# A change to a kernel

A Trainium2 kernel in raw Bass. Each change is traced through the code before it is run; then its result is given, and at the end why.

## The inputs

From the reference program:

~~~python
D_MODEL = 1024
BATCH = 1
SEQ = 256
DEPTH = 2
DEC_BATCH = 1
DEC_SEQ = 512
PAST_LEN = 128
N_MIXERS = 2
D_FF = 2816
FFN_RESIDUAL_WEIGHT = 0.5
CONV_WIDTH = 31
CONV_HALF = CONV_WIDTH // 2
N_HEADS = 8
QK_NOPE_DIM = 128
QK_ROPE_DIM = 64
V_HEAD_DIM = 128
Q_LORA_RANK = 384
KV_LORA_RANK = 256
ROPE_THETA = 10000.0
Q_BLOCK = 128
NORM_EPS = 1e-6
kernel_name = 'hybrid_conformer_mla_encoder'
_drawn_inputs = setup_inputs
def setup_inputs(seed: int = 0) -> dict:
    key = jax.random.key(seed)
    ks = iter(jax.random.split(key, 64))
    def w(shape, fan_in):
        return jax.random.normal(next(ks), shape, jnp.float32) * fan_in ** -0.5
    def g(n):
        return 1.0 + 0.01 * jax.random.normal(next(ks), (n,), jnp.float32)
    def b(n):
        return 0.01 * jax.random.normal(next(ks), (n,), jnp.float32)
    p = {}
    p['x_prompt'] = jax.random.normal(next(ks), (BATCH, SEQ, D_MODEL), jnp.float32)
    p['x_sample'] = jax.random.normal(next(ks), (DEC_BATCH, DEC_SEQ, D_MODEL), jnp.float32)
    def add_ffn(prefix):
        p[prefix + '_pre_g'] = g(D_MODEL)
        p[prefix + '_w_gate'] = w((D_MODEL, D_FF), D_MODEL)
        p[prefix + '_w_up'] = w((D_MODEL, D_FF), D_MODEL)
        p[prefix + '_w_down'] = w((D_FF, D_MODEL), D_FF)
        p[prefix + '_post_g'] = g(D_MODEL)
    add_ffn('l0_ffn1')
    p['l0_mix_pre_g'] = g(D_MODEL)
    p['l0_conv_w_pw1'] = w((D_MODEL, 2 * D_MODEL), D_MODEL)
    p['l0_conv_b_pw1'] = b(2 * D_MODEL)
    p['l0_conv_w_dw'] = w((CONV_WIDTH, D_MODEL), CONV_WIDTH)
    p['l0_conv_b_dw'] = b(D_MODEL)
    p['l0_conv_ln_g'] = g(D_MODEL)
    p['l0_conv_ln_b'] = b(D_MODEL)
    p['l0_conv_w_pw2'] = w((D_MODEL, D_MODEL), D_MODEL)
    p['l0_conv_b_pw2'] = b(D_MODEL)
    p['l0_mix_post_g'] = g(D_MODEL)
    add_ffn('l0_ffn2')
    add_ffn('l1_ffn1')
    p['l1_mix_pre_g'] = g(D_MODEL)
    p['l1_mla_w_dq'] = w((D_MODEL, Q_LORA_RANK), D_MODEL)
    p['l1_mla_q_norm_g'] = g(Q_LORA_RANK)
    p['l1_mla_w_uq'] = w((Q_LORA_RANK, N_HEADS * (QK_NOPE_DIM + QK_ROPE_DIM)), Q_LORA_RANK)
    p['l1_mla_w_dkv'] = w((D_MODEL, KV_LORA_RANK + QK_ROPE_DIM), D_MODEL)
    p['l1_mla_kv_norm_g'] = g(KV_LORA_RANK)
    p['l1_mla_w_uk'] = w((KV_LORA_RANK, N_HEADS * QK_NOPE_DIM), KV_LORA_RANK)
    p['l1_mla_w_uv'] = w((KV_LORA_RANK, N_HEADS * V_HEAD_DIM), KV_LORA_RANK)
    p['l1_mla_w_o'] = w((N_HEADS * V_HEAD_DIM, D_MODEL), N_HEADS * V_HEAD_DIM)
    p['l1_mix_post_g'] = g(D_MODEL)
    add_ffn('l1_ffn2')
    return p
def setup_inputs(seed=0):
    import zlib
    import numpy as np
    out = dict(_drawn_inputs(seed))
    spreads = {}
    factors = {'l0_ffn1_pre_g': 7.749,
     'l0_ffn1_post_g': 8.0,
     'l0_mix_pre_g': 7.321,
     'l0_conv_b_pw1': 4.33,
     'l0_conv_ln_g': 5.233,
     'l0_conv_ln_b': 4.063,
     'l0_mix_post_g': 7.168,
     'l0_ffn2_pre_g': 8.0,
     'l0_ffn2_post_g': 8.0,
     'l1_ffn1_pre_g': 8.0,
     'l1_ffn1_post_g': 8.0,
     'l1_mix_pre_g': 8.0,
     'l1_mla_q_norm_g': 8.0,
     'l1_mla_kv_norm_g': 8.0,
     'l1_mix_post_g': 64.0,
     'l1_ffn2_pre_g': 64.0,
     'l1_ffn2_post_g': 64.0,
     'l0_conv_b_dw': 4.219,
     'l0_conv_b_pw2': 3.575}
    for name, (base, spread) in spreads.items():
        noise = np.random.default_rng([zlib.crc32(name.encode()), seed]).standard_normal(out[name].shape)
        drawn = base * np.exp(spread * noise) if base else spread * noise
        out[name] = __import__('jax').numpy.asarray(drawn.astype(out[name].dtype))
    for name, factor in factors.items():
        out[name] = (out[name] * factor).astype(out[name].dtype)
    return out
~~~

## The kernel

This version passes the check below. Parts that the changes do not touch are left out, as marked.

~~~python
from contextlib import ExitStack
from itertools import count
import concourse.bass as bass
from concourse import mybir
F32 = mybir.dt.float32
F32R = mybir.dt.float32r
I32 = mybir.dt.int32
ALU = mybir.AluOpType
ACT = mybir.ActivationFunctionType
AX_X = mybir.AxisListType.X
P = 128
D_MODEL = 1024
KT = D_MODEL // P
D_FF = 2816
PROMPT, SAMPLE = 256, 512
TOK = PROMPT + SAMPLE
TILES = TOK // P
HALF = TOK // 2
WIDE = 512
EPS = 1e-6
SUBS = ("ffn", "conv", "ffn", "ffn", "mla", "ffn")
CHUNKS = D_FF // P
FFN_BLOCKS = ((0, 4), (4, 2), (6, 4), (10, 4), (14, 4), (18, 4))
PLAIN = 4
MIXED = (6, 10, 14)
# ... lines 26 to 29 left out
CHAINED_CHUNKS, SPREAD_CHUNKS = (0, 1, 2, 4, 6), (3, 5, 7)
# ... lines 31 to 34 left out
PRODUCTS = [sum(POOL_TAPS[:c]) for c in range(CHAINS + 1)]
# ... lines 36 to 53 left out
NOPE, ROPE, VDIM = 128, 64, 128
# ... lines 55 to 70 left out
RING = 8
MLA_SLOTS = (0, 1, 2, 3, 4, 5, 6, 7, 0, 1, 2, 3, 0, 1, 2, 3, 0, 1, 2, 4, 5, 6, 7)
DQ, LATENT_W = 0, 4
QN_UNIT, KV_UNIT = (3, 9, 11, 13), (8, 10, 12, 14)
UNIT0, SLOT, LOADED, UNIT, SUM_NO = [], [], [], {}, {}
MIX_NO, AUX = {}, set()
FIRST_TURN = (1, 0, 0, 1, 0, 0)
def place_units():
    for b, kind in enumerate(SUBS):
        UNIT0.append(len(SLOT))
        free, turn = [list(range(4)), list(range(4, 8))], FIRST_TURN[b]
        def group(names, loaded=4, after=(0, 1, 2, 3)):
            slots = free[turn % 2]
            for i, name in enumerate(names):
                UNIT[name] = len(SLOT)
                SLOT.append(slots[i])
                LOADED.append(i < loaded)
            free[turn % 2] = [slots[i] for i in after]
            return turn + 1
# ... lines 90 to 92 left out
        elif kind == "conv":
            for i in range(0, 3 * KT, 4):
                turn = group([("conv", i + k) for k in range(4)])
        else:
            for c0, n in FFN_BLOCKS:
                for c in range(c0, c0 + n, 2):
                    if c < PLAIN:
                        turn = group([("column", b, c + k, g) for k in range(2) for g in range(2)])
                    else:
                        for g in range(2):
                            SUM_NO[len(SLOT)] = len(SUM_NO)
# ... lines 104 to 111 stand in the diff
                turn = group([("row", b, c, h) for h in range(2) for c in range(c0, c0 + n, 2)], 4,
                             (0, 1, 2, 3) if n == 4 else (2, 3, 0, 1))
place_units()
UNITS = len(SLOT)
LOADS = [sum(SLOT[i] == SLOT[u] and LOADED[i] for i in range(u + 1)) for u in range(UNITS)]
# ... lines 117 to 134 left out
    _col += _n
VECS = _col
PRE_ROW, POST_ROW, PW2_ROW, Q_ROW, KV_ROW, ROWS = 0, 6, 12, 13, 14, 15
# ... lines 138 to 147 stand in the diff
             (2, "l"), (2, "s"), (3, "p"), (2, "p"), (4, "h"), (4, "l"), (4, "s"), (4, "p")]
SUMS_BEHIND = {2: (0,), 3: (1, 2), 4: (3, 4, 5), 5: (6, 7, 8), 6: (9, 10, 11), 9: (12,), 12: (13,), 15: (14,), 18: (15,)}
SUMS_READY = {i: SUM_STEPS.index((i, "p")) + 1 for i in range(1, 5)}
THREE_PARTS = (1, 1, 0)
LAST_BANKS = (4, 5, 0, 1, 4, 5, 0, 1, 2, 3, 4, 5)
def out_bank(b, last, j):
# ... lines 154 to 159 left out
class Plan:
# ... lines 161 to 164 left out
        self.mix = {}
        self.pairs, self.lows = {}, [0]
# ... lines 167 to 176 left out
    def add(self, us, *step):
        self.steps.append(step)
        self.clock += us
    def free(self, unit, *event):
        self.freed[unit] = event
        self.free_at[unit] = self.clock
    def weights(self, ahead=7.0, until=None):
        while self.task < len(TASKS):
# ... lines 185 to 187 left out
            if until is None and u >= self.limit:
                break
            if until is None:
                first = max([i for i in (*SUM_NO, *MIX_NO) if i <= u], default=-9)
                need = range(u, u + 4) if kind in ("sums", "mix_sums") else (() if u < first + 4 else (u,))
                if any(before(i) is not None and (before(i) not in self.free_at or self.clock < self.free_at[before(i)]
# ... lines 194 to 201 stand in the diff
def block_start(c):
    return max(s for s, _ in FFN_BLOCKS if s <= c)
# ... lines 204 to 210 stand in the diff
    s = Plan()
    def up(b, c, half, middle=()):
        q = s.q[b, c, half]
        s.weights(until=column_unit(b, c) + 1)
        for part in range(2):
            s.add(4.15, "up", b, c, half, part, q)
# ... lines 217 to 223 left out
        for c, half in order:
            s.q[b, c, half] = len(s.q)
    def down(b, n, t, h, j):
        c0, nc = blocks(b)[n]
        d = len(s.d)
        s.d[b, n, t, h] = d
        ffn, last = SUBS[b] == "ffn", n == len(blocks(b)) - 1
# ... lines 231 to 241 left out
        s.pairs[b, c, g] = m
# ... lines 243 to 253 left out
    def mixes(b, n):
        c0 = FFN_BLOCKS[n][0]
        for i, (_, w, *_) in enumerate(MIXES):
            u = UNIT["mix", b, c0, w]
            for t in range(3):
                d = len(s.d)
                s.d[b, n, i, t] = d
                s.weights(until=u)
# ... lines 262 to 270 stand in the diff
        if not more:
            for t in range(TILES + 1):
                if t >= 1:
# ... lines 274 to 307 left out
    def turn(b, t):
# ... lines 309 to 311 left out
    def convolution(b):
# ... lines 313 to 315 left out
        def splits(**until):
            nonlocal pool
            before_ = s.split
# ... lines 319 to 392 left out
    def opening(b, order):
        for i, (c, half) in enumerate(order):
            middle = []
            if i == 0 and b == 0:
                middle = [("pre", 0, 3), ("enter", 4), ("pre", 0, 4), ("enter", 5), ("pre", 0, 5)]
            if SUBS[b] == "conv" and i == 1:
                middle = [("turn", b, 4), ("up_middle", b, c, half, s.q[b, c, half]), ("turn", b, 5)]
            if SUBS[b] == "ffn" and i == 3:
                middle = [("turn", b, 5)] + [("spill", b, 5)] * (b > 0)
# ... lines 402 to 412 left out
    for b, kind in enumerate(SUBS):
# ... lines 414 to 425 left out
        if kind == "ffn":
            first = [(c, half) for half in range(2) for c in range(PLAIN)]
            number_ups(b, first)
            opening(b, first)
            for n, (c0, nc) in enumerate(FFN_BLOCKS):
                for c in range(max(c0, PLAIN), c0 + nc, 2):
# ... lines 432 to 438 stand in the diff
                    for h in range(2):
                        for t in range(TILES):
                            down(b, n, t, h, TILES * h + t)
                            for k in SUMS_BEHIND.get(8 + TILES * h + t, ()) if n == 0 else ():
                                s.add(0, "block_sum", b, k)
            last_down(b)
        elif kind == "conv":
            first = [(c, half) for half in range(2) for c in range(2)]
# ... lines 447 to 557 left out
def trunk(nc, x_in, weights, vectors, rows, rope_in, spread_in, bias_in, ident_in, y_out, x_kept):
    work = plan()
    with ExitStack() as ctx:
        place, spot = [(nc.sbuf_base + 31) // 32 * 32], {}
# ... lines 562 to 568 left out
        def over(name, shape, offset, dt=F32):
            return nc.alloc_sbuf_tensor_at(name, shape, dt, offset=offset)
        def sem(name):
            return ctx.enter_context(nc.semaphore(name))
# ... lines 573 to 575 left out
        hid = sbuf("hid", [P, 2, 4, TOK], F32R)
        w_hi = sbuf("w_hi", [P, RING, D_MODEL], F32R)
        w_stage = sbuf("w_stage", [P, RING, D_MODEL])
# ... lines 579 to 585 left out
        rope = sbuf("rope", [P, TILES, 2, ROPE])
        stat = sbuf("stat", [P, 2, TILES, 8])
        pair = sbuf("pair", [P, 2, 6, 2])
# ... lines 589 to 600 left out
        gates = [act_out[:, 0, 0:HALF], act_out[:, 1, 0:HALF], junk[:, 0:HALF], junk[:, WIDE:WIDE + HALF]]
        assert room >= block_bytes + 3 * HALF * 4, room
        mix_bytes = 2 * 2 * HALF * 4
        mix_at = {"A11": spot["hid"], "A12": spot["hid"] + mix_bytes, "A22": spot["hid"] + 2 * mix_bytes,
                  "S1": spot["hid"] + 3 * mix_bytes, "S2": spot["g_pre"]}
# ... lines 606 to 612 stand in the diff
        cin = over("cin", [P, CIN_SLOTS, D_MODEL], spot["y"])
        co = over("co", [P, KT, TOK], spot["hid"])
        pacc = over("pacc", [P, 2, CONV_OUT], spare)
        spread_w_at = (spare + 2 * CONV_OUT * 4 + 31) // 32 * 32
        spread_w = over("spread_w", [P, 2, SPREAD * GROUP], spread_w_at)
# ... lines 618 to 642 left out
        ps = ctx.enter_context(nc.psum_tensor("ps", [P, 8, WIDE], F32))
        x_loaded = [sem(f"x_loaded{t}") for t in range(TILES)]
        vec_loaded, ident_loaded, rope_loaded = sem("vec_loaded"), sem("ident_loaded"), sem("rope_loaded")
        pre_loaded, post_loaded, lat_g_loaded = sem("pre_loaded"), sem("post_loaded"), sem("lat_g_loaded")
        w_loaded = [sem(f"w_loaded{s}") for s in range(RING)]
        w_rounded, w_split = sem("w_rounded"), sem("w_split")
        up_full, act_done, prod_done, h_hi, up_done = (
            sem(n) for n in ("up_full", "act_done", "prod_done", "h_hi", "up_done"))
        out_full, y_done, y_sq, y_gain, x_done, x_sq = (
            sem(n) for n in ("out_full", "y_done", "y_sq", "y_gain", "x_done", "x_sq"))
        xn_ready, turn_full, turn_hi, turn_done = (
            sem(n) for n in ("xn_ready", "turn_full", "turn_hi", "turn_done"))
        newton = sem("newton")
        pair_full, pair_first, pair_sum, gate_done, pair_prod, pair_hi, pair_done = (sem(n) for n in (
# ... lines 657 to 662 stand in the diff
        spread_loaded = [sem(f"spread_loaded{g}") for g in range(GROUPS)]
        sent = [sem(f"sent{g}") for g in range(GROUPS)]
        brought = [sem(f"brought{c}") for c in SPREAD_CHUNKS]
        ln_full, ln_stat, ln_xh, ln_back, ln_act, ln_hi, ln_done = (
            sem(n) for n in ("ln_full", "ln_stat", "ln_xh", "ln_back", "ln_act", "ln_hi", "ln_done"))
        lat_full, lat_sq, rope_part, lat_done = (
            sem(n) for n in ("lat_full", "lat_sq", "rope_part", "lat_done"))
        lat_turn_full, lat_hi, lat_turned = sem("lat_turn_full"), sem("lat_hi"), sem("lat_turned")
        blanks, blank_ready = sem("blanks"), sem("blank_ready")
        rq_full, rq_done, rq_turn_full, qr_hi, qr_done = (
            sem(n) for n in ("rq_full", "rq_done", "rq_turn_full", "qr_hi", "qr_done"))
        proj_full, proj_hi, proj_done = sem("proj_full"), sem("proj_hi"), sem("proj_done")
# ... lines 675 to 678 left out
        def cols(half):
            return slice(half * HALF, (half + 1) * HALF)
# ... lines 681 to 695 left out
        def sum_parts(b, i, part):
            def block(n, j):
# ... lines 698 to 701 left out
            hi, lo = raw_sums[i][:, 0], raw_sums[i][:, 1]
            if part == "h":
                return lo, block(one, 0), block(two, 0), op
            if part == "l":
                return hi, block(one, 1), block(two, 1), op
            if part == "s":
                return lo, lo, hi, ALU.add
            return sums[i][:, 1], lo, sums[i][:, 0].bitcast(F32), ALU.subtract
        def sum_group(u):
# ... lines 711 to 718 stand in the diff
            return c - max(s for s, _ in FFN_BLOCKS if s <= c)
        def wait_free(engine, u):
            if before(u) is None:
                return
            what, n = work.freed[before(u)]
            if what == "up":
                engine.wait_ge(up_full, n)
            elif what == "out":
                engine.wait_ge(out_full, n)
            elif what == "pair":
                engine.wait_ge(pair_full, n)
            elif what == "latent":
                engine.wait_ge(lat_full, n)
# ... lines 732 to 738 stand in the diff
            return xn[rows_, i, h + 1, cols_] if h + 1 < HEADS else qr7[i][rows_, cols_]
        def keys_of(h, i):
            return last_kn[:, i, :] if h == HEADS - 1 else kn[:, h % 2, i, :]
# ... lines 742 to 772 left out
        block = ctx.enter_context(nc.Block())
        @block.sync
        def _(sp):
# ... lines 776 to 822 left out
            load(6)
            load(7)
            for u in [i for i in range(RING, UNITS) if LOADED[i]]:
# ... lines 826 to 832 stand in the diff
                        if b > 0:
                            sp.wait_ge(y_gain, TILES * b)
                        row(g_post[:, :], POST_ROW + b, post_loaded)
                    if u == middle and kind != "mla" and b + 1 < len(SUBS):
                        sp.wait_ge(xn_ready, TILES * (b + 1))
                        row(g_pre[:, :], PRE_ROW + b + 1, pre_loaded)
                if u == UNIT0[1] + 12:
                    sp.wait_ge(pair_done, work.lows[(CHUNKS - PLAIN) // 2])
# ... lines 841 to 843 left out
                if u == UNIT0[2]:
                    sp.wait_ge(y_done, work.out_start[1] + 2 * TILES)
# ... lines 846 to 887 left out
        def _(pool):
            done = [0, 0]
            for kind, *at in work.steps:
# ... lines 891 to 905 left out
                elif kind == "split":
                    u, = at
                    s = SLOT[u]
                    if u > UNIT0[4]:
# ... lines 910 to 917 stand in the diff
                                       ALU.subtract).then_inc(w_split, 1)
                elif kind == "sums":
                    u, = at
                    n, (b1, b2, t12, t4) = 4 * SUM_NO[u], [w_stage[:, SLOT[u + i], :] for i in range(4)]
                    for i in range(2):
                        pool.wait_ge(w_loaded[SLOT[u + i]], 16 * LOADS[u + i])
                        wait_free(pool, u + 2 + i)
                    pool.tensor_tensor(t12[:, 0:WIDE], b2[:, 0:WIDE], b1[:, 0:WIDE], ALU.subtract).then_inc(w_sum, 1)
                    pool.wait_ge(w_sum, n + 1)
                    pool.tensor_tensor(t12[:, WIDE:], b2[:, WIDE:], t12[:, 0:WIDE], ALU.subtract).then_inc(w_sum, 1)
                    pool.tensor_tensor(b2[:, 0:WIDE], b2[:, WIDE:], b2[:, 0:WIDE], ALU.subtract).then_inc(w_sum, 1)
                    pool.wait_ge(w_sum, n + 2)
                    pool.tensor_tensor(t4[:, 0:WIDE], b1[:, WIDE:], t12[:, WIDE:], ALU.subtract).then_inc(w_sum, 1)
# ... lines 931 to 962 left out
        def _(pe):
# ... lines 964 to 993 left out
            def up_middle(b, c, half, q):
                for k in range(4, 6):
                    for g in range(2):
                        mm3(ps[:, 2 * (q % 2) + g, 0:HALF], unit(column_unit(b, c) + g, k * P, P), both(xn, k, cols(half)),
                            False, False)
            def winograd(b, c, g, i, m):
                u, (a, w) = UNIT["pair", b, c, g, 0], PRODUCTS7[i]
# ... lines 1001 to 1006 stand in the diff
                if i < 3 and g == 0 and c == block_start(c) and block_start(c - 1) in MIXED:
                    last = FFN_BLOCKS.index((block_start(c - 1), 4))
                    pe.wait_ge(y_done, work.d[b, last, len(MIXES) - 1, i] + 1)
                if i == 3:
                    pe.wait_ge(pair_first, m + 1)
                elif i == 5 and g:
                    pe.wait_ge(*((pair_prod, 4 * (m // 2) + 1) if mixed(c) else (pair_done, work.lows[m // 2] + 1)))
# ... lines 1014 to 1019 left out
            def down(b, n, t, h, j, d):
                c0, nc_ = blocks(b)[n]
                last = n == len(blocks(b)) - 1
# ... lines 1023 to 1044 left out
                for k in range(nc_):
                    if SUBS[b] == "mla" and (t, h) == (0, 0):
                        pe.wait_ge(w_split, SPLITS[row_unit(b, c0 + k)])
                    if SUBS[b] == "ffn" and t in (0, 3) and h == 0:
                        if n == 0:
                            pe.wait_ge(up_done, work.q[b, k, t // 3] + 1)
                        elif k % 2 == 0:
                            pe.wait_ge(pair_done, work.lows[work.pairs[b, c0 + k, 1] // 2] + (3 if t == 0 else 4))
# ... lines 1053 to 1056 left out
                    mm = mm3(ps[:, out_bank(b, last, j), :], src, w, k == 0, k == nc_ - 1)
                mm.then_inc(out_full, 1)
            def mix_product(b, n, i, t, d):
                c0 = FFN_BLOCKS[n][0]
                no, p = mix_no(b, c0), work.pairs[b, c0 + 2, 1] // 2
                a, w, banks, first, _, _ = MIXES[i]
# ... lines 1063 to 1081 stand in the diff
                pe.wait_ge(xn_ready, no + 1)
                for i in range(2):
                    if t in (2, 4) and b > 0:
                        pe.wait_ge(y_done, work.out_end[b - 1] - (2 if t == 2 else 0))
                    elif t in (0, 1) and no > 0:
                        pe.wait_ge(turn_done, 2 * (no - 1) + i + 1)
                    elif t in (3, 5):
                        pe.wait_ge(turn_done, 2 * (no - 2) + i + 1)
# ... lines 1090 to 1286 left out
                elif kind == "value":
                    value(*at)
        @block.scalar
# ... lines 1290 to 1299 stand in the diff
                    act.wait_ge(w_sum, 4 * SUM_NO[first] + (0, 3, 2, 4)[u - first])
                act.activation(w_hi[:, s, 0:n], w_stage[:, s, 0:n], ACT.Copy).then_inc(w_rounded, 1)
            def up(b, c, half, part, q):
                if part == 0:
# ... lines 1304 to 1318 left out
            def winograd(b, c, g, i, m):
                no = m // 2
                if i == 0:
# ... lines 1322 to 1324 left out
                    act.activation(first_p[:, :], ps[:, PAIR_BANKS[g][0], 0:HALF], ACT.Copy).then_inc(pair_first, 1)
                elif i in (2, 4, 5, 6):
                    o = (2, 4, 5, 6).index(i)
                    _, n, chunk, half = PAIR_OUT[o]
                    if g == 0:
                        act.wait_ge(pair_sum, 7 * m + n)
                        act.activation(gates[o], gates[o], ACT.Silu).then_inc(gate_done, 1)
# ... lines 1332 to 1356 stand in the diff
                    act.wait_ge(sum_step, 16 * FFNS.index(b) + n + 1)
                    act.activation(sums[i][:, 0], raw_sums[i][:, 1], ACT.Copy).then_inc(sum_hi, 1)
            def spill(b, t):
                act.wait_ge(xn_ready, norm_no(b, t) + 1)
                act.dma_start(x_kept[toks(t), :], x[:, t, :]).then_inc(spilled, 16)
            def reload(b):
                act.wait_ge(pair_full, 7 * work.pairs[b, CHUNKS - 2, 1] + 4)
# ... lines 1364 to 1390 left out
            def turn(b, t):
# ... lines 1392 to 1403 left out
            def product(c, k):
                n, chunk = PRODUCTS[c] + k, CHAINED_CHUNKS[c]
# ... lines 1406 to 1442 left out
            def proj(h, i):
                no, bank = 6 * h + i, 2 + i % 2
                act.wait_ge(proj_full, no + 1)
                if i < 2:
                    to, src = qn[:, h % 2, 0, cols(i)], ps[:, bank, 0:HALF]
                elif i < 4:
                    to, src = keys_of(h, 0)[:, cols(i - 2)], ps[:, bank, 0:HALF]
                else:
                    t0, nt = (0, 4) if i == 4 else (4, 2)
                    to = values_of(h, 0)[:, t0:t0 + nt, :]
# ... lines 1453 to 1461 left out
            def probs_turn(n):
# ... lines 1463 to 1466 left out
                act.activation(pt[j % 2][0][:, 0:nt, n % 2 * P:(n % 2 + 1) * P], ps[:, 4 + n % 2, 0:nt * P].rearrange(
                    "p (a n) -> p a n", a=nt), ACT.Copy).then_inc(pt_hi, 1)
            def value(j):
                act.wait_ge(pv_full, j + 1)
                q0 = j % 3 * 2 * P
                act.activation(xn[:, 0, j // 3, q0:q0 + 2 * P], ps[:, 6 + j % 2, 0:2 * P], ACT.Copy).then_inc(o_hi, 1)
            vec_waited = False
            for kind, *at in work.steps:
# ... lines 1475 to 1477 left out
                if kind == "split":
                    split(*at)
                elif kind == "up":
# ... lines 1481 to 1490 stand in the diff
                    spill(*at)
                elif kind == "reload":
                    reload(*at)
# ... lines 1494 to 1526 left out
        def _(dve):
# ... lines 1528 to 1578 left out
            def take(b, c, half, q):
                c0 = max(s for s, _ in FFN_BLOCKS if s <= c)
                up_ps = ps[:, 2 * (q % 2) + 1, 0:HALF]
                dve.wait_ge(act_done, q + 1)
                dve.tensor_tensor(up_ps, act_out[:, q % 2, 0:HALF], up_ps, ALU.mult).then_inc(prod_done, 1)
# ... lines 1584 to 1589 stand in the diff
                    return ps[:, PAIR_BANKS[g][k % 3], 0:HALF]
                def summed(out, other):
                    dve.tensor_tensor(out, bank(i), other[:, :], ALU.add).then_inc(pair_sum, 1)
                def out_of(o):
                    return bank(PAIR_OUT[o][0]) if g else gates[o]
                def times_gate(o):
# ... lines 1596 to 1610 stand in the diff
                        dve.wait_ge(pair_hi, work.lows[no] + o + 1)
                        dve.tensor_tensor(hid[:, 1, at_, cols(half)], out_of(o), hid[:, 0, at_, cols(half)].bitcast(F32),
                                          ALU.subtract).then_inc(pair_done, 1)
                if i == 6:
                    low(2)
# ... lines 1616 to 1620 left out
                elif i == 2:
                    if g == 0:
                        dve.wait_ge(pair_prod, 4 * no)
# ... lines 1624 to 1629 left out
                elif i == 4:
                    dve.wait_ge(pair_sum, 7 * m + 3)
                    summed(first_p[:, :], r_sum)
                    summed(out_of(1), u_sum)
                    times_gate(1)
                elif i == 5:
# ... lines 1636 to 1697 stand in the diff
            def block_sum(b, n):
                i, part = SUM_STEPS[n]
                f = FFNS.index(b)
                if (i, part) == (4, "h"):
# ... lines 1702 to 1706 left out
                if part == "p":
                    dve.wait_ge(sum_hi, 4 * f + [k for k, p in SUM_STEPS if p == "s"].index(i) + 1)
                out, one, two, op = sum_parts(b, i, part)
                dve.tensor_tensor(out, one, two, op).then_inc(sum_step, 1)
            def down(b, n, t, h, j, d):
                last = n == len(blocks(b)) - 1
# ... lines 1713 to 1917 left out
            def proj(h, i):
                no, bank = 6 * h + i, 2 + i % 2
                dve.wait_ge(proj_hi, no + 1)
                if i < 2:
                    to, src = [qn[:, h % 2, j, cols(i)] for j in range(2)], ps[:, bank, 0:HALF]
                elif i < 4:
                    to, src = [keys_of(h, j)[:, cols(i - 2)] for j in range(2)], ps[:, bank, 0:HALF]
                else:
                    t0, nt = (0, 4) if i == 4 else (4, 2)
                    to = [values_of(h, j)[:, t0:t0 + nt, :] for j in range(2)]
# ... lines 1928 to 1942 left out
            def probs_turn(n):
                nt, j = Q_KEYS[n % 6][1] // P, n // 2
                dve.wait_ge(pt_hi, n + 1)
                to = [pt[j % 2][i][:, 0:nt, n % 2 * P:(n % 2 + 1) * P] for i in range(2)]
# ... lines 1947 to 1954 left out
            for kind, *at in work.steps:
# ... lines 1956 to 1967 left out
                elif kind == "mix_sums":
                    mix_sums(*at)
                elif kind == "mix_sum":
# ... lines 1971 to 1978 stand in the diff
                    post(*at)
                elif kind == "root":
                    root(*at)
# ... lines 1982 to 2021 left out
def kernel(**inputs):
# ... lines 2023 to 2041 left out
    for kind, pre in WEIGHT_SETS:
        if kind == "ffn":
            gate, up, down = (a[pre + n] for n in ("w_gate", "w_up", "w_down"))
            for c0, n in FFN_BLOCKS:
                for c in range(c0, c0 + n, 2):
                    for part, k in ((gate, 0), (up, 0), (gate, 1), (up, 1)) if c < PLAIN else (
                            (gate, 0), (gate, 1), (up, 0), (up, 1)):
                        columns(part, c + k)
                if c0 in MIXED:
                    def quarter(name):
# ... lines 2052 to 2058 stand in the diff
                    for c in range(c0, c0 + n, 2):
                        put(np.concatenate([down[k * P:(k + 1) * P, h * WIDE:(h + 1) * WIDE] for k in (c, c + 1)], 1))
        elif kind == "conv":
# ... lines 2062 to 2100 left out
        c0 = SPREAD_CHUNKS[g // PHASES] * P + g % PHASES * GROUP
# ... lines 2102 to 2116 left out
    rope = np.stack([np.concatenate([cos, cos], 1), np.concatenate([-sin, sin], 1)], 1)
    rope = rope.reshape(TILES, P, 2, ROPE).transpose(1, 0, 2, 3)
# ... lines 2119 to 2131 left out
~~~

## The check

Each version is built for the chip and then run in the instruction-level simulator with its race detector on. The run must end, and the outputs must be finite and agree with the reference within bounds. A version can fail by a data race, a semaphore race, a deadlock, NaN or inf, wrong values, a read of memory that it has not written, or a refusal by the build. The simulator fills memory that was never written with NaN and refuses most reads of bytes that still belong to an earlier tile.

## Change 1, to the kernel above

~~~diff
--- before.py
+++ after.py
@@ -104,8 +104,8 @@
                             turn = group([("pair", b, c, g, k) for k in range(4)], 2, (0, 2, 3, 1))
                 if c0 in MIXED:
                     MIX_NO[len(SLOT)] = len(MIX_NO)
-                    AUX.add(len(SLOT) + 3)
-                    turn = group([("mix", b, c0, w) for w in ("B11", "B21", "T2", "B12")], 4, (3, 0, 1, 2))
+                    AUX.add(len(SLOT))
+                    turn = group([("mix", b, c0, w) for w in ("B12", "B21", "B11", "T2")])
                     MIX_NO[len(SLOT)] = len(MIX_NO)
                     turn = group([("mix", b, c0, w) for w in ("T1", "T3", "B22", "T4")])
                     continue
@@ -138,10 +138,11 @@
 PRODUCTS7 = (("A11", "B11"), ("S2", "T2"), ("A12", "B21"), ("S3", "T3"), ("S1", "T1"), ("A22", "T4"), ("S4", "B22"))
 PAIR_UNIT = {"B11": (0, 0), "B21": (0, 1), "T3": (1, 0), "B22": (1, 1), "T1": (2, 0), "T2": (2, 1), "T4": (3, 0)}
 PAIR_BANKS = ((0, 1, 2), (3, 6, 7))
-MIXES = (("A11", "B11", (0, 1, 2), True, 0, 0), ("A12", "B21", (4, 5, 4), True, 0, 0),
+MIXES = (("A12", "B21", (0, 1, 2), True, 0, 0), ("A11", "B11", (0, 1, 2), True, 0, 0),
          ("S2", "T2", (0, 1, 2), False, 0, 1), ("S1", "T1", (3, 6, 7), True, 3, 1),
          ("S3", "T3", (0, 1, 2), False, 3, 1), ("S4", "B22", (3, 6, 7), False, 0, 1),
          ("A22", "T4", (0, 1, 2), False, 3, 0))
+MIX_SUMS_BEHIND = {(0, 0): (1,), (0, 1): (2,), (0, 2): (3,), (1, 0): (4,), (2, 0): (5,)}
 MIX_BLOCKS = ("A21", "A12", "A11", "A22")
 PAIR_OUT = ((2, 2, 0, 1), (4, 5, 1, 0), (5, 6, 0, 0), (6, 7, 1, 1))
 SUM_STEPS = [(1, "h"), (1, "l"), (1, "s"), (3, "h"), (3, "l"), (3, "s"), (1, "p"), (2, "h"),
@@ -194,8 +195,8 @@
                                                   + (ahead if LOADED[i] else 0.0)) for i in need):
                     break
             self.add(0.0, kind, u)
-            if kind == "mix_sums" and u + 3 in AUX:
-                self.free(u + 3, "mix", 3 * MIX_NO[u] + 2)
+            if kind == "mix_sums" and u in AUX:
+                self.free(u, "mix", MIX_NO[u] + 1)
             self.task += 1
             if until is None:
                 break
@@ -204,7 +205,7 @@
 def mixed(c):
     return block_start(c) in MIXED
 def mix_no(b, c):
-    return MIX_NO[UNIT["mix", b, block_start(c), "B11"]] // 2
+    return MIX_NO[UNIT["mix", b, block_start(c), "B12"]] // 2
 def before(u):
     return max((i for i in range(u) if SLOT[i] == SLOT[u]), default=None)
 def plan():
@@ -262,9 +263,9 @@
                 s.add(1.37, "mix", b, n, i, t, d)
                 if t == 2:
                     s.free(u, "out", d + 1)
+                for part in MIX_SUMS_BEHIND.get((i, t), ()):
+                    s.add(0, "mix_sum", b, c0 + 2, part)
                 s.weights()
-            if i < 2:
-                s.add(0, "late_sum", b, n, i)
     def last_down(b):
         n = len(blocks(b)) - 1
         more = b + 1 < len(SUBS)
@@ -432,7 +433,8 @@
                     for g in range(2):
                         products(b, c, g)
                     if mixed(c):
-                        s.add(0, "mix_sum", b, c)
+                        for part in range(4) if c == c0 else (0,):
+                            s.add(0, "mix_sum", b, c, part)
                 if mixed(c0):
                     mixes(b, n)
                 elif n < len(FFN_BLOCKS) - 1:
@@ -606,7 +608,7 @@
         mix = {n: over(f"mix_{n}", [P, 2, 2, HALF], at, F32R) for n, at in mix_at.items()}
         raw_mix = {n: over(f"raw_mix_{n}", [P, 2, 2, HALF], at) for n, at in mix_at.items()}
         mix["S3"], mix["S4"] = mix["A11"], mix["A12"]
-        raw_a21 = over("raw_a21", [P, 2, HALF], spot["rope"])
+        raw_s3 = over("raw_s3", [P, 2, HALF], spot["rope"])
         raw_s4 = [over("raw_s4", [P, HALF], spot["g_pre"] + mix_bytes), r_sum]
         y_gained = over("y_gained", [P, D_MODEL], spot["xn"])
         blank = over("blank", [P, 2 * P], spot["hid"])
@@ -657,6 +659,7 @@
             "pair_full", "pair_first", "pair_sum", "gate_done", "pair_prod", "pair_hi", "pair_done"))
         sum_step, sum_hi, w_sum, spilled = (sem(n) for n in ("sum_step", "sum_hi", "w_sum", "spilled"))
         mix_w, mix_raw, mix_hi, mix_lo = (sem(n) for n in ("mix_w", "mix_raw", "mix_hi", "mix_lo"))
+        mix_copied = sem("mix_copied")
         pads, taps_full, tap_done, product_done, pool_added, conv_done = (sem(n) for n in (
             "pads", "taps_full", "tap_done", "product_done", "pool_added", "conv_done"))
         bias_loaded, gathered = sem("bias_loaded"), sem("gathered")
@@ -711,8 +714,8 @@
             return next((i for i in range(u - 3, u + 1) if i in SUM_NO), None)
         def mix_group(u):
             return next((i for i in range(u - 3, u + 1) if i in MIX_NO), None)
-        def mix_sums_done(u):
-            return 3 * MIX_NO[u] + 2 if u + 3 in AUX else 3 * (MIX_NO[u] - 1) + 6
+        def mix_place():
+            return ps[:, 4:6, :].rearrange("p a n -> p (a n)")
         def unit_columns(u):
             return WIDE if sum_group(u) == u - 3 else D_MODEL
         def hid_chunk(c):
@@ -732,7 +735,7 @@
             elif what == "proj":
                 engine.wait_ge(proj_full, n)
             elif what == "mix":
-                engine.wait_ge(mix_w, n)
+                engine.wait_ge(mix_copied, n)
             else:
                 engine.wait_ge(pv_full, n)
         def qr(h, i, rows_, cols_):
@@ -826,7 +829,7 @@
                 for b, kind in enumerate(SUBS):
                     if kind == "conv":
                         continue
-                    middle = UNIT0[b] + KV_UNIT[1] if kind == "mla" else UNIT["pair", b, FFN_BLOCKS[-1][0], 0, 0]
+                    middle = UNIT0[b] + KV_UNIT[1] if kind == "mla" else UNIT["pair", b, CHUNKS - 2, 0, 0]
                     if u == middle:
                         if kind == "ffn":
                             sp.wait_ge(y_done, work.d[b, len(FFN_BLOCKS) - 2, len(MIXES) - 1, 2] + 1)
@@ -910,8 +913,11 @@
                         pool.wait_ge(blanks, done[1])
                     pool.wait_ge(w_rounded, SPLITS[u])
                     n, first = unit_columns(u), sum_group(u)
-                    if mix_group(u) is not None:
-                        pool.wait_ge(mix_w, mix_sums_done(mix_group(u)))
+                    of = mix_group(u)
+                    if of in AUX and u == of + 2:
+                        pool.wait_ge(mix_w, 7 * (MIX_NO[of] // 2) + 1)
+                    elif of is not None and of not in AUX and u == of + 2:
+                        pool.wait_ge(mix_w, 7 * (MIX_NO[of] // 2) + 6)
                     if first is not None:
                         pool.wait_ge(w_sum, 4 * SUM_NO[first] + 4)
                     pool.tensor_tensor(w_lo[:, s, 0:n], w_stage[:, s, 0:n], w_hi[:, s, 0:n].bitcast(F32),
@@ -1001,6 +1007,8 @@
                 unit_, column = PAIR_UNIT[w]
                 if i == 0:
                     pe.wait_ge(*((pair_done, work.lows[m // 2]) if g else (gate_done, 4 * (m // 2))))
+                    if g and mixed(c) and c > block_start(c):
+                        pe.wait_ge(mix_lo, 7 * mix_no(b, c) + 2)
                 pe.wait_ge(w_split, SPLITS[u + (0, 2, 2, 2, 2, 3, 3)[i]])
                 if a[0] == "S":
                     pe.wait_ge(sum_step, 16 * FFNS.index(b) + SUMS_READY[int(a[1])])
@@ -1063,19 +1071,16 @@
                 u = UNIT["mix", b, c0, w]
                 if t == 0:
                     pe.wait_ge(w_split, SPLITS[u])
-                    if a in ("A11", "A22"):
-                        pe.wait_ge(pair_done, work.lows[p] + (2 if a == "A11" else 3))
-                    elif a[0] == "S":
-                        pe.wait_ge(mix_lo, 7 * no + {"S2": 3, "S1": 4, "S3": 5, "S4": 7}[a])
-                if i == 1:
-                    pe.wait_ge(y_done, work.d[b, n, 1, 0] + 1 if t == 2 else work.d[b, n, 0, 0])
-                elif i == 3:
-                    pe.wait_ge(pair_prod, 4 * (p + 1))
-                elif i > 1:
-                    pe.wait_ge(y_done, work.d[b, n, {2: 0, 4: 2, 5: 3, 6: 4}[i], t] + 1)
+                    if a[0] == "A":
+                        pe.wait_ge(pair_done, work.lows[p] + {"A12": 1, "A11": 2, "A22": 3}[a])
+                    else:
+                        pe.wait_ge(mix_lo, 7 * no + {"S2": 3, "S1": 4, "S4": 6, "S3": 7}[a])
+                before_ = {1: 0, 2: 1, 4: 2, 5: 3, 6: 4}.get(i)
+                if before_ is not None:
+                    pe.wait_ge(y_done, work.d[b, n, before_, t] + 1)
                 for e in range(2):
                     mm = mm3(ps[:, banks[t], :], [mix[a][:, j, e, toks(t)] for j in range(2)], unit(u, e * WIDE, WIDE),
-                             first and e == 0, e == 1, chained=i != 1)
+                             first and e == 0, e == 1, chained=i > 0)
                 mm.then_inc(out_full, 1)
             def turn(b, t):
                 no = norm_no(b, t)
@@ -1290,10 +1295,10 @@
         def _(act):
             def split(u):
                 s, n, first, of = SLOT[u], unit_columns(u), sum_group(u), mix_group(u)
-                if of is not None and of + 3 in AUX and u == of + 2:
-                    act.wait_ge(mix_w, 3 * MIX_NO[of] + 2)
-                elif of is not None and of + 3 not in AUX and u != of + 2:
-                    act.wait_ge(mix_w, 3 * (MIX_NO[of] - 1) + {0: 3, 1: 4, 3: 6}[u - of])
+                if of in AUX and u == of + 3:
+                    act.wait_ge(mix_w, 7 * (MIX_NO[of] // 2) + 2)
+                elif of is not None and of not in AUX and u != of + 2:
+                    act.wait_ge(mix_w, 7 * (MIX_NO[of] // 2) + {0: 5, 1: 3, 3: 7}[u - of])
                 elif first is None or u == first:
                     act.wait_ge(w_loaded[s], 16 * LOADS[u])
                 else:
@@ -1332,25 +1337,40 @@
                     else:
                         act.wait_ge(pair_prod, 4 * no + o + 1)
                         if not mixed(c):
-                            act.activation(hid[:, 0, hid_chunk(c) + chunk, cols(half)],
-                                           ps[:, PAIR_BANKS[1][i % 3], 0:HALF], ACT.Copy).then_inc(pair_hi, 1)
+                            to = hid[:, 0, hid_chunk(c) + chunk, cols(half)]
                         elif o > 0:
-                            act.activation(mix[MIX_BLOCKS[o]][:, 0, hid_chunk(c) // 2, :], gates[o], ACT.Copy
-                                           ).then_inc(pair_hi, 1)
-            def mix_sum(b, c):
+                            to = mix[MIX_BLOCKS[o]][:, 0, hid_chunk(c) // 2, :]
+                        else:
+                            return
+                        act.activation(to, ps[:, PAIR_BANKS[1][i % 3], 0:HALF], ACT.Copy).then_inc(pair_hi, 1)
+            def mix_sums(u):
+                b12 = u if u in AUX else u + 1
+                act.wait_ge(w_loaded[SLOT[b12]], 16 * LOADS[b12])
+                b, c0 = next((at[1], at[2]) for at, i in UNIT.items() if i == u)
+                n = FFN_BLOCKS.index((c0, 4))
+                if u not in AUX:
+                    act.wait_ge(mix_w, 7 * (MIX_NO[u] // 2) + 2)
+                elif FFN_BLOCKS[n - 1][0] in MIXED:
+                    act.wait_ge(mix_w, 7 * (MIX_NO[u] // 2))
+                else:
+                    act.wait_ge(y_done, work.d[b, n - 1, TILES - 1, 1] + 1)
+                act.activation(mix_place(), w_stage[:, SLOT[b12], :], ACT.Copy).then_inc(mix_copied, 1)
+            def mix_sum(b, c, part):
                 no, e = mix_no(b, c), hid_chunk(c) // 2
-                for k, name in ((2, "S2"), (1, "S1")):
-                    act.wait_ge(mix_raw, 8 * no + 4 * e + k)
-                    act.activation(mix[name][:, 0, e, :], raw_mix[name][:, 1, e, :], ACT.Copy).then_inc(mix_hi, 1)
-            def late_sum(b, n, i):
-                no = mix_no(b, FFN_BLOCKS[n][0])
-                act.wait_ge(out_full, work.d[b, n, i, 2] + 1)
-                act.wait_ge(mix_raw, 8 * no + 8)
-                if i == 0:
-                    act.activation(mix["S3"][:, 0], raw_a21[:, :, :], ACT.Copy).then_inc(mix_hi, 1)
-                else:
-                    for e in range(2):
-                        act.activation(mix["S4"][:, 0, e, :], raw_s4[e][:, :], ACT.Copy).then_inc(mix_hi, 1)
+                if part == 0:
+                    act.wait_ge(mix_raw, 10 * no + 5 * e + 2)
+                    act.activation(mix["S2"][:, 0, e, :], gates[3], ACT.Copy).then_inc(mix_hi, 1)
+                    act.wait_ge(mix_raw, 10 * no + 5 * e + 3)
+                    act.activation(mix["S1"][:, 0, e, :], ps[:, 7, 0:HALF], ACT.Copy).then_inc(mix_hi, 1)
+                elif part > 3:
+                    n = FFN_BLOCKS.index((block_start(c), 4))
+                    act.wait_ge(out_full, work.d[b, n, part - 4, 2] + 1)
+                    act.wait_ge(mix_raw, 10 * no + 10)
+                    if part == 4:
+                        for e in range(2):
+                            act.activation(mix["S4"][:, 0, e, :], raw_s4[e][:, :], ACT.Copy).then_inc(mix_hi, 1)
+                    else:
+                        act.activation(mix["S3"][:, 0], raw_s3[:, :, :], ACT.Copy).then_inc(mix_hi, 1)
             def block_sum(b, n):
                 i, part = SUM_STEPS[n]
                 if part == "s":
@@ -1481,10 +1501,10 @@
                     up(*at)
                 elif kind == "pair":
                     winograd(*at)
+                elif kind == "mix_sums":
+                    mix_sums(*at)
                 elif kind == "mix_sum":
                     mix_sum(*at)
-                elif kind == "late_sum":
-                    late_sum(*at)
                 elif kind == "block_sum":
                     block_sum(*at)
                 elif kind == "spill":
@@ -1584,6 +1604,12 @@
                 dve.wait_ge(h_hi, ffn_no(b, q) + 1)
                 dve.tensor_tensor(hid[:, 1, c - c0, cols(half)], up_ps, hid[:, 0, c - c0, cols(half)].bitcast(F32),
                                   ALU.subtract).then_inc(up_done, 1)
+            def mixed_low(b, c, o):
+                no, e = work.pairs[b, c, 1] // 2, hid_chunk(c) // 2
+                block = mix[MIX_BLOCKS[o]]
+                dve.wait_ge(pair_hi, work.lows[no] + o)
+                dve.tensor_tensor(block[:, 1, e, :], ps[:, PAIR_BANKS[1][(4, 5, 6)[o - 1] % 3], 0:HALF],
+                                  block[:, 0, e, :].bitcast(F32), ALU.subtract).then_inc(pair_done, 1)
             def winograd(b, c, g, i, m):
                 no = m // 2
                 def bank(k):
@@ -1596,15 +1622,12 @@
                     if g:
                         dve.wait_ge(pair_sum, 7 * m + PAIR_OUT[o][1])
                         dve.wait_ge(gate_done, 4 * no + o + 1)
-                        to = out_of(o) if not mixed(c) else raw_a21[:, hid_chunk(c) // 2, :] if o == 0 else gates[o]
+                        to = gates[0] if mixed(c) and o == 0 else out_of(o)
                         dve.tensor_tensor(to, gates[o], out_of(o), ALU.mult).then_inc(pair_prod, 1)
                 def low(o):
                     if g and mixed(c):
-                        if o > 0:
-                            block, e = mix[MIX_BLOCKS[o]], hid_chunk(c) // 2
-                            dve.wait_ge(pair_hi, work.lows[no] + o)
-                            dve.tensor_tensor(block[:, 1, e, :], gates[o], block[:, 0, e, :].bitcast(F32),
-                                              ALU.subtract).then_inc(pair_done, 1)
+                        if o in (1, 2):
+                            mixed_low(b, c, o)
                     elif g:
                         _, _, chunk, half = PAIR_OUT[o]
                         at_ = hid_chunk(c) + chunk
@@ -1636,62 +1659,74 @@
                     summed(out_of(2), u_sum)
                     times_gate(2)
                     low(1)
+                    if g and mixed(c):
+                        e = hid_chunk(c) // 2
+                        dve.wait_ge(pair_prod, 4 * no + 3)
+                        dve.tensor_tensor(raw_s3[:, e, :], out_of(2), gates[0], ALU.subtract).then_inc(mix_raw, 1)
                 elif i == 6:
                     dve.wait_ge(pair_sum, 7 * m + 4)
                     summed(out_of(3), first_p)
                     times_gate(3)
                     low(3)
             def mix_sums(u):
-                n, slots = 3 * MIX_NO[u], [w_stage[:, SLOT[u + i], :] for i in range(4)]
-                for i in range(4):
+                n, slots = 7 * (MIX_NO[u] // 2), [w_stage[:, SLOT[u + i], :] for i in range(4)]
+                dve.wait_ge(mix_copied, MIX_NO[u] + 1)
+                for i in (2, 3) if u in AUX else (0, 2, 3):
                     dve.wait_ge(w_loaded[SLOT[u + i]], 16 * LOADS[u + i])
-                if u + 3 in AUX:
-                    b11, _, b22, b12 = slots
-                    dve.tensor_tensor(b12, b12, b11, ALU.subtract).then_inc(mix_w, 1)
+                if u in AUX:
+                    _, _, b11, b22 = slots
+                    dve.tensor_tensor(mix_place(), mix_place(), b11, ALU.subtract).then_inc(mix_w, 1)
                     dve.wait_ge(mix_w, n + 1)
-                    dve.tensor_tensor(b22, b22, b12, ALU.subtract).then_inc(mix_w, 1)
+                    dve.tensor_tensor(b22, b22, mix_place(), ALU.subtract).then_inc(mix_w, 1)
                 else:
                     b11, b12, b22, b21 = slots
-                    dve.tensor_tensor(b11, b12, b11, ALU.subtract).then_inc(mix_w, 1)
-                    dve.tensor_tensor(b12, b22, b12, ALU.subtract).then_inc(mix_w, 1)
-                    dve.tensor_tensor(b21, b21, b22, ALU.subtract).then_inc(mix_w, 1)
-                    dve.wait_ge(mix_w, n + 2)
-                    dve.tensor_tensor(b21, b21, b11, ALU.add).then_inc(mix_w, 1)
-            def mix_sum(b, c):
+                    dve.tensor_tensor(b12, b22, mix_place(), ALU.subtract).then_inc(mix_w, 1)
+                    dve.tensor_tensor(mix_place(), mix_place(), b11, ALU.subtract).then_inc(mix_w, 1)
+                    dve.wait_ge(mix_w, n + 4)
+                    dve.tensor_copy(b11, mix_place()).then_inc(mix_w, 1)
+                    dve.tensor_tensor(mix_place(), b22, mix_place(), ALU.subtract).then_inc(mix_w, 1)
+                    dve.wait_ge(mix_w, n + 6)
+                    dve.tensor_tensor(b21, b21, mix_place(), ALU.subtract).then_inc(mix_w, 1)
+            def mix_sum(b, c, part):
                 no, e = mix_no(b, c), hid_chunk(c) // 2
-                raw = 8 * no + 4 * e
-                a11, a12, a22 = gates[2], gates[1], gates[3]
-                s1, s2 = raw_mix["S1"][:, 1, e, :], raw_mix["S2"][:, 1, e, :]
-                a21 = raw_a21[:, e, :]
-                dve.wait_ge(pair_prod, 4 * (work.pairs[b, c, 1] // 2) + 4)
-                dve.tensor_tensor(s1, a21, a22, ALU.add).then_inc(mix_raw, 1)
-                dve.wait_ge(mix_raw, raw + 1)
-                dve.tensor_tensor(s2, s1, a11, ALU.subtract).then_inc(mix_raw, 1)
-                dve.tensor_tensor(a21, a11, a21, ALU.subtract).then_inc(mix_raw, 1)
-                dve.wait_ge(mix_raw, raw + 2)
-                dve.tensor_tensor(raw_s4[e][:, :], a12, s2, ALU.subtract).then_inc(mix_raw, 1)
-                dve.wait_ge(mix_raw, raw + 4)
-                for k, name, low in ((1, "S2", s2), (2, "S1", s1)):
-                    dve.wait_ge(mix_hi, 7 * no + 2 * e + k)
-                    dve.tensor_tensor(mix[name][:, 1, e, :], low, mix[name][:, 0, e, :].bitcast(F32), ALU.subtract
+                raw, hi = 10 * no + 5 * e, 7 * no + 2 * e
+                p12, p11, p22 = (ps[:, k, 0:HALF] for k in (6, 7, 3))
+                if part == 0:
+                    dve.wait_ge(pair_prod, 4 * (work.pairs[b, c, 1] // 2) + 4)
+                    dve.wait_ge(mix_raw, raw + 1)
+                    dve.tensor_tensor(gates[3], p22, raw_s3[:, e, :], ALU.subtract).then_inc(mix_raw, 1)
+                    dve.wait_ge(mix_raw, raw + 2)
+                    dve.tensor_tensor(p11, p11, gates[3], ALU.add).then_inc(mix_raw, 1)
+                    dve.tensor_tensor(raw_s4[e][:, :], p12, gates[3], ALU.subtract).then_inc(mix_raw, 1)
+                elif part == 1:
+                    mixed_low(b, c, 3)
+                elif part == 2:
+                    dve.tensor_tensor(p22, p22, raw_s3[:, e, :], ALU.subtract).then_inc(mix_raw, 1)
+                    dve.wait_ge(mix_raw, raw + 5)
+                    dve.wait_ge(mix_hi, hi + 1)
+                    dve.tensor_tensor(mix["S2"][:, 1, e, :], p22, mix["S2"][:, 0, e, :].bitcast(F32), ALU.subtract
                                       ).then_inc(mix_lo, 1)
-            def late_sum(b, n, i):
-                no = mix_no(b, FFN_BLOCKS[n][0])
-                dve.wait_ge(out_full, work.d[b, n, i, 2] + 1)
-                if i == 0:
-                    dve.wait_ge(mix_hi, 7 * no + 5)
-                    dve.tensor_tensor(mix["S3"][:, 1], raw_a21[:, :, :], mix["S3"][:, 0].bitcast(F32), ALU.subtract
+                elif part == 3:
+                    dve.wait_ge(mix_hi, hi + 2)
+                    dve.tensor_tensor(mix["S1"][:, 1, e, :], p11, mix["S1"][:, 0, e, :].bitcast(F32), ALU.subtract
                                       ).then_inc(mix_lo, 1)
                 else:
-                    for e in range(2):
-                        dve.wait_ge(mix_hi, 7 * no + 6 + e)
-                        dve.tensor_tensor(mix["S4"][:, 1, e, :], raw_s4[e][:, :], mix["S4"][:, 0, e, :].bitcast(F32),
-                                          ALU.subtract).then_inc(mix_lo, 1)
+                    n = FFN_BLOCKS.index((block_start(c), 4))
+                    dve.wait_ge(out_full, work.d[b, n, part - 4, 2] + 1)
+                    if part == 4:
+                        for e in range(2):
+                            dve.wait_ge(mix_hi, 7 * no + 5 + e)
+                            dve.tensor_tensor(mix["S4"][:, 1, e, :], raw_s4[e][:, :], mix["S4"][:, 0, e, :].bitcast(F32),
+                                              ALU.subtract).then_inc(mix_lo, 1)
+                    else:
+                        dve.wait_ge(mix_hi, 7 * no + 7)
+                        dve.tensor_tensor(mix["S3"][:, 1], raw_s3[:, :, :], mix["S3"][:, 0].bitcast(F32), ALU.subtract
+                                          ).then_inc(mix_lo, 1)
             def mix_out(b, n, i, t, d):
                 _, _, banks, _, row, h = MIXES[i]
                 dst = y[:, row + t, half_row(h)]
                 dve.wait_ge(out_full, d + 1)
-                last = {1: 0, 4: 3, 5: 2}.get(i)
+                last = {4: 3, 5: 2}.get(i)
                 if last is not None:
                     dve.wait_ge(y_done, work.d[b, n, last, t] + 1)
                 dve.tensor_tensor(dst, dst, ps[:, banks[t], :], ALU.add).then_inc(y_done, 1)
@@ -1971,8 +2006,6 @@
                     mix_sum(*at)
                 elif kind == "mix":
                     mix_out(*at)
-                elif kind == "late_sum":
-                    late_sum(*at)
                 elif kind == "down":
                     down(*at)
                 elif kind == "post":
@@ -2052,7 +2085,7 @@
                         r, h = int(name[1]) - 1, int(name[2]) - 1
                         put(np.concatenate([down[k * P:(k + 1) * P, h * WIDE:(h + 1) * WIDE]
                                             for k in (c0 + r, c0 + r + 2)], 1))
-                    for name in ("B11", "B21", "B22", "B12", "B11", "B12", "B22", "B21"):
+                    for name in ("B12", "B21", "B11", "B22", "B11", "B12", "B22", "B21"):
                         quarter(name)
                     continue
                 for h in range(2):
~~~

### Trace

1. Hunks in order.
- Units: group 1 becomes B12, B21, B11, T2, and AUX holds its first unit.
- MIXES: A12·B21 goes first on banks 0,1,2. `MIX_SUMS_BEHIND` is new.
- Plan: B12 is freed by `mix_copied`. `mix_no` is looked up by B12, and `mix_sum` has parts 0 to 5.
- SBUF: `raw_s3` replaces `raw_a21` at `rope`.
- New semaphore `mix_copied`; `mix_place()` is banks 4 and 5.
- SP: the row load moves to pair unit 20.
- Pool, PE and ACT: new counts on `mix_w`, `mix_lo`, `pair_done`.
- ACT: the hi copies of the A blocks and S1 come from PSUM; `mix_sums` copies B12 to PSUM.
- DVE: `mixed_low`, new `mix_sums` and `mix_sum`.
- Host: the quarter order changes.

2. Weight algebra. The host puts B12, B21, B11, B22 | B11, B12, B22, B21, which fits the unpacking `_, _, b11, b22` and `b11, b12, b22, b21`. Group 1: place = B12−B11, then T2 = B22−place. Group 2: T3 = B22−B12, place = T1, T1 copied to b11, place = B22−T1 = T2, and last B21−T2. The old code gave (B21−B22)+T1, the same value.

3. `mix_w` counts, 7 per block. Group 1 gives 1, 2. Group 2 gives T3 = 3, place = 4, T1 copy = 5, place = 6, T4 = 7. ACT waits 2 for T2 and `{0: 5, 1: 3, 3: 7}` for T1, T3, T4. Pool waits 1 for B11, whose last DVE reader is op 1, and 6 for B22, whose last reader is op 6. RAW through place is guarded by `n + 1`, `n + 4`, `n + 6`. Two overwrites of place, ops 4 and 6, follow reads on DVE itself, with no wait between. All counts agree.

4. Can B12 be overwritten before it is read? In group 2, `dve.wait_ge(mix_copied, MIX_NO[u] + 1)` precedes the write to b12. In group 1 the reload waits `mix_copied` at MIX_NO+1, after the ACT copy. Only ACT increments it, in order. Closed.

5. Are banks 4 and 5 free at the copy? For block 6 ACT waits for y_done of the last down of block (4,2). For blocks 10 and 14 it waits mix_w 7k, so every place access of the prior block is past. Group 2 waits 7k+2. The mix products no longer touch banks 4 and 5. The last down into bank 4 follows PE's product with T4, whose split waited for 7. Closed.

6. Could ACT stall on that y_done before doing the work that y_done needs? Group 1 takes the side last held by pair (8, g0): the turns are row X, 6g0 X+1, 6g1 X, 8g0 X+1, 8g1 X, mix1 X+1. `before(i) not in self.free_at` keeps the step behind pair 8g0, which stands after block 4's downs in the plan. A forced `until` comes later still. Group 2 waits on DVE's group 1, issued earlier. No cycle in the printed order.

7. Activations. raw_s3 = A11−A21 (bank 7 minus gates[0]); gates[3] = A22−S3 = S2; bank 7 becomes A11+S2 = S1; raw_s4 = A12−S2. The old definitions are S1 = A21+A22, S2 = S1−A11, S3 = A11−A21, S4 = A12−S2: equal. Part 2 recomputes p22−raw_s3, the same fp32 value as gates[3], for the low half.

8. `mix_raw`, 5 per e: raw_s3 1, S2 2, S1 3, S4 4, p22 5. ACT waits 2 and 3, and 10 in part 4 or 5. `mix_hi`: e=0 gives 1, 2; e=1 gives 3, 4; S4 gives 5, 6; S3 gives 7. `mix_lo`: 1 to 4, then S4 5, 6, then S3 7. PE's `{"S2": 3, "S1": 4, "S4": 6, "S3": 7}` fits. `pair_done` runs A12 +1, A11 +2, A22 +3, the last from part 1.

9. Is bank 7 overwritten before ACT and `mixed_low` read A11? `low(2)` at i=6 waits pair_hi before part 0 writes p11. Bank 3 is overwritten only in part 2, after part 1's `mixed_low(b, c, 3)` waited for the A22 hi copy. For c=8 g=1, PE waits `mix_lo, 7 * mix_no(b, c) + 2`, which covers all of e=0's reads of banks 3, 6, 7. Product i=3 waits mix_lo 4, covering e=1.

10. Can ACT and DVE be in one PSUM bank together? At i=5, times_gate(2) brings pair_prod to 4·no+3. ACT then copies bank 7 to A11, and DVE waits the same count and reads bank 7 for raw_s3, possibly at the same time. Part 0 likewise reads bank 3 while ACT may copy A22 from it. Both are reads of the same bytes, so no value hazard follows in a memory model. The Trainium skill's PSUM page says two engines on one bank and quadrant collide, reads against reads included. That would matter on silicon; whether the check's detector counts it is not shown. It stays a possible fault of kind B.

11. Products. i=0 waits A12's pair_done, by which time pair 8 g0's readers of banks 0 to 2 are past on DVE. i=1 restarts those banks (`first` True) after y_done of i=0, tile t, so y's read-modify-write is ordered without the removed `{1: 0}`. i=2 accumulates S2·T2 onto A11·B11, as required. i=3 starts banks 3, 6, 7; i=4 adds S3·T3; i=5 adds S4·B22 over S1·T1; i=6 finishes row 3. The waits `{1: 0, 2: 1, 4: 2, 5: 3, 6: 4}` name the previous user of each bank set. What `chained` does stands in left-out lines; the flag is now false only for the stand-alone product, now i=0.

12. Buffer reuse. S4 lands on A12 after out_full of (0, 2), part 4 standing behind (1, 0). S3 lands on A11 after out_full of (1, 2), behind (2, 0). `raw_s3` is 2·384·4 = 3072 bytes, and rope is 6·2·64·4 = 3072. r_sum holds raw_s4[1] until part 4, before the next block's pairs. gates[3] is rewritten only after part 2 waited for ACT's S2 copy.

13. Operands. Each new DVE tensor_tensor has at most one PSUM input, as in place with b11, or bank with gates or raw_s3. No Pool operand is in PSUM. The two-bank view is 1024 fp32 per partition on DVE and ACT, not a matmul; the Trainium skill's advanced page lets one instruction read several banks. PSUM writes are fp32.

14. Row load. Unit ("pair", b, 20, 0, 0) exists and is loaded. SP waits for block 14's last y_done, whose units come earlier in load order; S2 at g_pre is dead by then. The `late_sum` dispatches leave both engines together with their plan step. ACT's `return` for o=0 increments nothing, matching the three `pair_hi` of a mixed pair.

15. Weighing. Counts, algebra and reuse close. The riskiest new access is raw_s3's read of bank 7 beside ACT's copy; both wait for times_gate(2)'s write through pair_prod, and the bank's next write waits pair_hi through low(2). The residual risk is a bank-conflict report. A pass is forecast.

Verdict before the run: it passes the check (chance of passing: 77 in 100).

### Result

The version failed with a data race.

~~~text
PsumBankConflict: PSUM bank conflict (core 0): Activation READ(ps) and the earlier DVE READ(ps) both use PSUM bank 7, partitions 0-31, and nothing orders them: the earlier instruction is DVE instruction #157 and engine Activation is only synchronized with DVE instructions through #155.
Prior Instruction I-23998 : DVE TensorTensor wait:S[pair_prod]>=7 out=[dt.float32@raw_s3_87_set:[[768, 128], [1, 384]]] in=[dt.float32@ps_set+3584:[[4096, 128], [1, 384]], dt.float32@act_out_58_set:[[1024, 128], [1, 384]]] op=AluOpType.subtract  update:S[mix_raw]++1
Current Instruction I-20296 : ACT Activation wait:S[pair_prod]>=7 out=[dt.float32r@mix_A11_77_set:[[1536, 128], [1, 384]]] in=[dt.float32@ps_set+3584:[[4096, 128], [1, 384]], 0, 1, 0] func=ActivationFunctionType.Copy  update:S[pair_hi]++1
~~~

## Trying a fix

Step 10 found this. Both instructions wait `pair_prod` 7, 4·1+3: DVE's `raw_s3` and ACT's A11 copy, both reading bank 7. DVE must wait `pair_hi` for A11 first. Bank 3's `gates[3]` read in part 0 needs A22's count, 3, likewise.

~~~diff
--- before.py
+++ after.py
@@ -1663,4 +1663,5 @@
                         e = hid_chunk(c) // 2
                         dve.wait_ge(pair_prod, 4 * no + 3)
+                        dve.wait_ge(pair_hi, work.lows[no] + 2)
                         dve.tensor_tensor(raw_s3[:, e, :], out_of(2), gates[0], ALU.subtract).then_inc(mix_raw, 1)
                 elif i == 6:
@@ -1694,4 +1695,5 @@
                 if part == 0:
                     dve.wait_ge(pair_prod, 4 * (work.pairs[b, c, 1] // 2) + 4)
+                    dve.wait_ge(pair_hi, work.lows[work.pairs[b, c, 1] // 2] + 3)
                     dve.wait_ge(mix_raw, raw + 1)
                     dve.tensor_tensor(gates[3], p22, raw_s3[:, e, :], ALU.subtract).then_inc(mix_raw, 1)
~~~

`pair_hi` rises once A11, then A22, has been copied, so each DVE read follows ACT's read of its bank. ACT's copies need only `pair_prod` counts that DVE has already issued, so no cycle forms, and no count changes. The remaining risk is a later fault that the first one hid, in the two-bank weight sums on banks 4 and 5 or in left-out lines. A pass is likely. Chance of passing: 80 in 100.

The patched version passed the check.

The run confirms that the message is gone and that no further fault shows; the patched version was not run on a chip. The patch cures the fault: in each of the two conflicting pairs, ACT's read now comes before DVE's. The bank 3 hunk was not tested alone. "DVE must wait `pair_hi` for A11 first" is too strong: any order between the two reads serves, ACT after the subtract included.

## Why change 1 failed

The Trainium skill's PSUM page gives the rule: two engines may not use one bank and quadrant at once, reads included. Colliding readers mostly get wrong data, with status 1004, so on a chip the values could be wrong if they overlap. Before the change, DVE wrote a mixed chunk's products to `gates[o]` or `raw_a21` in SBUF, and ACT copied `gates[o]`, so these reads shared no PSUM bank.

The trace in hindsight. Step 10 found the exact pair and let it go: "Both are reads of the same bytes, so no value hazard follows in a memory model." It cited the PSUM page against reads, then left open whether the check counts them, and step 15 still forecast a pass. The result shows that the check does count them.

Step 15 kept a bank-conflict report as the residual risk, but set against it the waits on the writes before and after; those order the reads against the writes, not the two reads against each other.

Step 10's second case, on bank 3 between ACT's A22 copy and the DVE subtract into `gates[3]`, was a hazard of the same kind, but the first conflict stopped the check before any report of it. The patched version orders it through `pair_hi`. The recounts of `mix_w`, `mix_raw`, `mix_hi` and `mix_lo` in steps 3 and 8 hold.

To carry over. When a change moves an operand from SBUF into PSUM, list every TensorE, ScalarE and VectorE access to that bank. Any two on different engines that share a 32-partition quadrant of it need an order, directly or through other waits, read against read included.
